# A change to a kernel

A Trainium2 kernel in Tile. Each change is traced through the code before it is run; then its result is given, and at the end why.

## The inputs

From the reference program:

~~~python
D_MODEL = 1024
BATCH = 1
SEQ = 2048
DEPTH = 2
DEC_BATCH = 8
DEC_SEQ = 8
PAST_LEN = 4096
PAGE_SIZE = 128
N_A = DEPTH // 2
N_B = DEPTH - N_A
D_RNN = D_MODEL
N_RNN_BLOCKS = 8
RNN_BLOCK = D_RNN // N_RNN_BLOCKS
CONV_W = 4
RGLRU_C = 8.0
N_HEADS = 16
HEAD_DIM = D_MODEL // N_HEADS
D_ATTN = N_HEADS * HEAD_DIM
Q_BLOCK = 128
EPS = 1e-6
kernel_name = "hawk_fox_yoco_step"
_drawn_inputs = setup_inputs
def setup_inputs(seed: int = 0) -> dict:
    key = jax.random.key(seed)
    ks = list(jax.random.split(key, 32))
    f32 = jnp.float32
    n_pages = PAST_LEN // PAGE_SIZE
    n_used = DEC_BATCH * n_pages
    n_pool = n_used + n_used // 4
    nrm = lambda k, s, sc: jax.random.normal(k, s, f32) * sc
    x_prompt = nrm(ks[0], (BATCH, SEQ, D_MODEL), 1.0)
    x_sample = nrm(ks[1], (DEC_BATCH, DEC_SEQ, D_MODEL), 1.0)
    b_f = jax.random.uniform(ks[2], (N_HEADS,), f32, 1.0, 6.0)
    cache_k = nrm(ks[3], (n_pool, PAGE_SIZE, N_HEADS, HEAD_DIM), 1.0)
    cache_v = nrm(ks[4], (n_pool, PAGE_SIZE, N_HEADS, HEAD_DIM), 1.0)
    cache_logf = jax.nn.log_sigmoid(nrm(ks[5], (n_pool, PAGE_SIZE, N_HEADS), 1.0) + b_f)
    state_rnn = nrm(ks[6], (N_A, DEC_BATCH, D_RNN), 0.5)
    state_conv = nrm(ks[7], (N_A, DEC_BATCH, CONV_W - 1, D_RNN), 1.0)
    page_table = jax.random.permutation(ks[8], n_pool)[:n_used].reshape(DEC_BATCH, n_pages).astype(jnp.int32)
    p_lam = jax.random.uniform(ks[9], (N_A, D_RNN), f32, 0.9, 0.999)
    return {
        "x_prompt": x_prompt,
        "x_sample": x_sample,
        "cache_k": cache_k,
        "cache_v": cache_v,
        "cache_logf": cache_logf,
        "state_rnn": state_rnn,
        "state_conv": state_conv,
        "page_table": page_table,
        "a_pre_norm": 1.0 + nrm(ks[10], (N_A, D_MODEL), 0.05),
        "a_post_norm": 1.0 + nrm(ks[11], (N_A, D_MODEL), 0.05),
        "a_w_in": nrm(ks[12], (N_A, D_MODEL, 2 * D_RNN), D_MODEL ** -0.5),
        "a_conv_w": nrm(ks[13], (N_A, CONV_W, D_RNN), CONV_W ** -0.5),
        "a_conv_b": nrm(ks[14], (N_A, D_RNN), 0.02),
        "a_w_ga": nrm(ks[15], (N_A, N_RNN_BLOCKS, RNN_BLOCK, RNN_BLOCK), RNN_BLOCK ** -0.5),
        "a_b_ga": nrm(ks[16], (N_A, D_RNN), 0.1),
        "a_w_gx": nrm(ks[17], (N_A, N_RNN_BLOCKS, RNN_BLOCK, RNN_BLOCK), RNN_BLOCK ** -0.5),
        "a_b_gx": nrm(ks[18], (N_A, D_RNN), 0.1),
        "a_lambda": jnp.log(p_lam) - jnp.log1p(-p_lam),
        "a_w_out": nrm(ks[19], (N_A, D_RNN, D_MODEL), D_RNN ** -0.5),
        "kv_norm": 1.0 + nrm(ks[20], (D_MODEL,), 0.05),
        "w_kv": nrm(ks[21], (D_MODEL, 2 * D_ATTN + N_HEADS), D_MODEL ** -0.5),
        "b_f": b_f,
        "b_pre_norm": 1.0 + nrm(ks[22], (N_B, D_MODEL), 0.05),
        "b_post_norm": 1.0 + nrm(ks[23], (N_B, D_MODEL), 0.05),
        "b_w_in": nrm(ks[24], (N_B, D_MODEL, 2 * D_ATTN), D_MODEL ** -0.5),
        "b_w_out": nrm(ks[25], (N_B, D_ATTN, D_MODEL), D_ATTN ** -0.5),
    }
def setup_inputs(seed=0):
    import zlib
    import numpy as np
    out = dict(_drawn_inputs(seed))
    spreads = {}
    factors = {}
    for name, (base, spread) in spreads.items():
        noise = np.random.default_rng([zlib.crc32(name.encode()), seed]).standard_normal(out[name].shape)
        drawn = base * np.exp(spread * noise) if base else spread * noise
        out[name] = __import__('jax').numpy.asarray(drawn.astype(out[name].dtype))
    for name, factor in factors.items():
        out[name] = (out[name] * factor).astype(out[name].dtype)
    return out
~~~

## The kernel

This version passes the check below. Parts that the changes do not touch are left out, as marked.

~~~python
# ... lines 1 to 4 stand in the diff
from concourse.bass import ds
from concourse.masks import make_identity
from concourse._compat import with_exitstack
F32 = mybir.dt.float32
F32R = mybir.dt.float32r
I32 = mybir.dt.int32
AF = mybir.ActivationFunctionType
ALU = mybir.AluOpType
AX = mybir.AxisListType
PSUM = bass.MemoryType.PSUM
DRAM = bass.MemoryType.DRAM
P = 128
D = 1024
KB = 8
SEQ = 2048
DB = 8
DS = 8
NSAMP = DB * DS
H = 16
HD = 64
NPG = 32
NPOOL = 320
NEG = -1.0e30
EPS = 1e-6
RSQRT_MAGIC = 1597463007.0
# ... lines 30 to 38 stand in the diff
OG = 1
NQ = 5
class Turns:
    def __init__(self, nc, pattern):
        table = {"V": nc.vector, "G": nc.gpsimd, "A": nc.scalar}
        self.engines = [table[c] for c in pattern]
        self.i = 0
    def __call__(self):
        e = self.engines[self.i % len(self.engines)]
        self.i += 1
        return e
def f(ap):
    return ap.bitcast(F32)
@with_exitstack
def tile_hawk_fox(
    ctx: ExitStack,
    tc: tile.TileContext,
    x_prompt, x_sample, cache_k, cache_v, cache_logf, state_rnn, state_conv, page_table,
    a_pre_norm, a_post_norm, a_w_in, a_conv_w, a_conv_b, a_w_ga, a_b_ga, a_w_gx, a_b_gx,
    a_lambda, a_w_out, kv_norm, w_kv, b_f, b_pre_norm, b_post_norm, b_w_in, b_w_out,
    y_p, y_s, k_p, v_p, logf_p, rnn_p, conv_p, k_s, v_s, logf_s, rnn_s, conv_s,
):
    nc = tc.nc
    V, A, G, T, S = nc.vector, nc.scalar, nc.gpsimd, nc.tensor, nc.sync
    def cp(eng, out, in_):
        if eng is A:
            A.copy(out, in_)
        elif eng is G:
# ... lines 67 to 94 left out
    def super_chunks(sizes, width):
        assert sum(sizes) == SEQ
        return [SC(i, sum(sizes[:i]), n, width) for i, n in enumerate(sizes)]
    sca, scb = super_chunks(CHUNKS_A, 384), super_chunks(CHUNKS_B, 512)
# ... lines 99 to 101 left out
    for s in sca:
        s.oh, s.ol = ({c0: dt_(f"o{x}{s.i}_{c0}", [D, C]) for c0, C in s.groups} for x in "hl")
    xh_d, xl_d = dt_("xhd", [D, CHUNKS_B[2]]), dt_("xld", [D, CHUNKS_B[2]])
    og_d = [dt_(f"ogd{qc}", [D, 512]) for qc in range(SEQ // 512)]
    x1s_d = dt_("x1s", [NSAMP, D])
    x1_d = dt_("x1", [SEQ, D])
    kth_d, ktl_d = dt_("kth", [D, SEQ]), dt_("ktl", [D, SEQ])
    qth_d, qtl_d = dt_("qth", [D, SEQ]), dt_("qtl", [D, SEQ])
    sg_d = dt_("sgd", [D, SEQ])
    v_d = dt_("vd", [SEQ, D])
    nc_d = dt_("ncd", [H, 4, SEQ])
    ks_d, vs_d = dt_("ksd", [NSAMP, D]), dt_("vsd", [NSAMP, D])
    qs_d = dt_("qsd", [2, DB, 32, 4, KB, DS])
    c_d = dt_("cd", [DB, 2, P, NPG, 8])
# ... lines 116 to 138 left out
    pt1 = ct("pt1", [1, DB * NPG], I32)
    S.dma_start(pt1[:, :], page_table.rearrange("b p -> (b p)").rearrange("(o n) -> o n", o=1))
    def sbuf(es, name, side=None):
        return es.enter_context(tc.tile_pool(name=name, bufs=1, side=side, reuse_waits="tile"))
    def banks(es, name, n):
        return es.enter_context(tc.tile_pool(name=name, bufs=n, space=PSUM, reuse_waits="tile"))
# ... lines 145 to 150 left out
    def rsqrt(ss, m, scale, post=None, w=1):
# ... lines 152 to 154 left out
        for it in range(3):
# ... lines 156 to 161 left out
            if it == 2 and post is not None:
# ... lines 163 to 180 left out
    lin = ExitStack()
    psum["dec"] = banks(ctx, "psd", 2)
    psum["mm"] = banks(lin, "mm0", 6)
    def prologue():
        with tc.tile_pool(name="pro", bufs=1, side="right") as pro:
            rows = pro.tile([43, D], F32, name="rows")
            S.dma_start(rows[0:1, :], a_pre_norm)
            S.dma_start(rows[1:5, :], a_conv_w[0])
            S.dma_start(rows[5:6, :], a_conv_b)
            S.dma_start(rows[6:7, :], a_b_ga)
            S.dma_start(rows[7:8, :], a_b_gx)
            S.dma_start(rows[8:9, :], a_lambda)
            S.dma_start(rows[9:10, :], kv_norm.rearrange("(o d) -> o d", o=1))
            S.dma_start(rows[10:11, :], b_pre_norm)
            S.dma_start(rows[11:35, :], state_conv[0].rearrange("b j d -> (b j) d"))
            S.dma_start(rows[35:43, :], state_rnn[0])
            tp = mmp()
            for k in range(KB):
                T.transpose(tp[:, k * 43:(k + 1) * 43], rows[:, k * P:(k + 1) * P], ident[:43, :43])
# ... lines 200 to 214 left out
            S.dma_start(wf[:, :, :], w_kv[:, 2 * D:2 * D + H].rearrange("(k p) m -> p k m", p=P))
# ... lines 216 to 219 left out
    def cache_sums(pro):
# ... lines 221 to 226 left out
        for b4 in range(2):
# ... lines 228 to 235 left out
            yield
# ... lines 237 to 243 left out
            yield
            for h in range(H):
                V.tensor_tensor_scan(cs[:, h, :], ones[:, :], lg[:, :, h], pre[:, h:h + 1], op0=ALU.mult, op1=ALU.add)
                if h % 4 == 3:
                    yield
            cT = pro.tile([P, 4, 2, NPG, 8], F32, name="cT", tag="cT", bufs=1)
            for g in range(4):
# ... lines 251 to 256 left out
                yield
            for b in range(4):
                for hg in range(2):
                    S.dma_start(c_d[b4 * 4 + b, hg], cT[:, b, hg])
    class Later:
        def __init__(self):
            self.t, self.q = 0, []
        def after(self, d, fn):
            self.q.append((self.t + d, fn))
# ... lines 266 to 278 left out
    def mm3(ps, lh, ll, rh, rl, nk):
        for k in range(nk):
            T.matmul(ps, lh(k), rh(k), start=(k == 0), stop=False)
            T.matmul(ps, lh(k), rl(k), start=False, stop=False)
            T.matmul(ps, ll(k), rh(k), start=False, stop=(k == nk - 1))
    stage, wkeep = ExitStack(), ExitStack()
    wpool = {"st": sbuf(stage, "stage", "right"), "ns": 2}
    wkept = sbuf(wkeep, "slots")
    wslots = [(wkept, 0), (wkept, 1), (wkept, 2), (wpool["st"], 3)]
    def wtile(k):
        pool, i = wslots.pop(0)
        wslots.append((pool, i))
# ... lines 291 to 293 left out
    class Weights:
        def __init__(self, parts, g=None):
            self.parts, self.g = parts, g
            self.st, self.t = [], []
        def fetch(self):
            kh = len(self.st)
            st = wpool["st"].tile([P, 4, 256], F32, name="wst", tag="wst", bufs=wpool["ns"])
            for col, src in self.parts:
                w = src.shape[1]
                S.dma_start(st[:, :, col:col + w], src[kh * 512:(kh + 1) * 512].rearrange("(k p) m -> p k m", p=P))
            self.st.append(st)
        def split(self):
            kh = len(self.t)
            wh, wl = wtile(4)
            st = self.st[kh]
            if self.g is None:
                cp(A, wh, st[:, :, :])
                tt(w_l(), wl, st[:, :, :], f(wh), ALU.subtract)
            else:
                for k in range(4):
                    gk = gv[:, kh * 4 + k, self.g:self.g + 1]
                    A.activation(wh[:, k, :], st[:, k, :], AF.Copy, scale=gk)
                    V.scalar_tensor_tensor(wl[:, k, :], st[:, k, :], gk, f(wh[:, k, :]), op0=ALU.mult, op1=ALU.subtract)
            self.t.append((wh, wl))
        def ready(self):
            while len(self.t) < 2:
                if len(self.st) == len(self.t):
# ... lines 321 to 327 left out
    class Feed:
        def __init__(self, todo):
            self.todo = [Weights(*a) for a in todo]
        def fetch(self):
            w = self.todo[0] if self.todo else None
            if w and len(w.st) < min(2, len(w.t) + wpool["ns"]):
                w.fetch()
        def split(self):
            w = self.todo[0] if self.todo else None
            if w and len(w.t) < len(w.st):
# ... lines 338 to 340 left out
    class Out:
        def __init__(self, src, slots):
            self.src, self.slots = src, slots
            self.raw, self.t = [], []
# ... lines 345 to 347 left out
        def fetch(self):
            j, q = divmod(len(self.raw), 4)
            if j < 2:
                raw = wpool["st"].tile([P, 2, 512], F32, name="wst", tag="wst", bufs=wpool["ns"])
                S.dma_start(raw[:, :, :], self.src[q * 256:(q + 1) * 256, j * 512:(j + 1) * 512].rearrange("(k p) m -> p k m", p=P))
                self.raw.append(raw)
        def split(self, n):
            while len(self.t) < n:
# ... lines 356 to 360 left out
                raw = self.raw[i]
                cp(A, wh, raw[:, :, :])
                tt(V, wl, raw[:, :, :], f(wh), ALU.subtract)
                self.t.append((wh, wl))
# ... lines 365 to 371 left out
    def sumsq(pool, srcs, m):
        parts = small.tile([P, 2], F32, name="sq2", tag="sq2")
        for i, src in enumerate(srcs):
            junk = pool.tile([P, 512], mybir.dt.bfloat16, name="junk", tag="junk")
            A.activation(junk[:m, :], src[:m, :], AF.Square, accum_out=parts[:m, i:i + 1])
# ... lines 377 to 386 left out
    class Norm0:
        def __init__(self, s, pool):
            self.s, self.pool = s, pool
            self.apreB = pool.tile([P, D], F32, name="apreB")
            self.xts, self.n = [], 0
            self.load(0)
            S.dma_start(self.apreB[:, :], a_pre_norm.broadcast_to([P, D]))
            for i in range(1, A0_BUFS):
                self.load(i)
        def load(self, i):
            if i < len(self.s.tiles):
                col, m, samp, tok = self.s.tiles[i]
                xt = self.pool.tile([P, D], F32, name="xt", tag="xt", bufs=A0_BUFS)
                S.dma_start(xt[:m, :], xs_flat if samp else xp_flat[tok:tok + m])
                self.xts.append(xt)
        def norm(self, n):
# ... lines 403 to 418 left out
            r = rsqrt(ss[:, :w], P, 1.0 / D, w=w)
# ... lines 420 to 423 left out
        def turned(self, xh, xl, todo):
            while todo:
# ... lines 426 to 431 left out
                yield done
    def phase_a1(s, xh, xl, a0, feed, wk, out, then, begin):
# ... lines 434 to 436 left out
        def front(n, c0, C, ups, us, up, W):
            so = sm if c0 == 0 else 0
# ... lines 439 to 445 left out
            if so:
                us8 = uc[:, :sm].rearrange("p (b q) -> p b q", b=DB)
# ... lines 448 to 451 left out
                cp(G, st_s[:, n, 0:24].rearrange("p (b j) -> p b j", b=DB), us[:, :, DS:])
            if s is sca[-1] and c0 == s.groups[-1][0]:
# ... lines 454 to 459 left out
        def gates(n, c0, C, uc, uh, ul, gh, gl):
# ... lines 461 to 469 left out
        def decay(n, c0, C, uc, tr, ti):
            a = wk.tile([P, mh], F32, name="a", tag="a", bufs=4)
            if c0 == 0:
                ws[n] = wk.tile([P, s.cols], F32, name="w", tag="w", bufs=2)
            w = ws[n][:, c0:c0 + C]
# ... lines 475 to 480 left out
        def scan(n, c0, C, a, w, ti, tg):
            so = sm if c0 == 0 else 0
            tt(G, ti[:, :C], ti[:, :C], w, ALU.mult)
            h = w
            if so:
                for b in range(DB):
# ... lines 487 to 492 left out
            if s is sca[-1] and c0 == s.groups[-1][0]:
# ... lines 494 to 499 left out
            S.dma_start(s.oh[c0][n * P:(n + 1) * P, :], f(oh[:, :C]))
            S.dma_start(s.ol[c0][n * P:(n + 1) * P, :], f(ol[:, :C]))
        pend, ready, scans = None, [], []
        def gated():
            n, c0, C, uc, uh, ul, tg, gh, gl = pend
            return (*gates(n, c0, C, uc, uh, ul, gh, gl),)
        def decayed(tr, ti):
            n, c0, C, uc, uh, ul, tg, gh, gl = pend
            a, w = decay(n, c0, C, uc, tr, ti)
            ready.append((n, c0, C, a, w, ti, tg))
            if n == KB - 1:
                A.activation(w, w, AF.Sqrt, scale=0.25)
                scans.append(ready.pop())
# ... lines 513 to 517 left out
        for n in range(KB):
            W = feed.take()
            gst = wk.tile([P, 2, P], F32, name="gst", tag="gst")
            S.dma_start(gst[:, 0, :], a_w_ga[0, n])
            S.dma_start(gst[:, 1, :], a_w_gx[0, n])
            gh = wk.tile([P, 2, P], F32R, name="gh", tag="gh", bufs=2)
# ... lines 524 to 526 left out
            for gi, (c0, C) in enumerate(s.groups):
                while covered < c0 + C:
                    covered = next(a0)
                so = sm if c0 == 0 else 0
                tn = C - so
                rh, rl = (lambda k: xh[:, k, c0:c0 + C]), (lambda k: xl[:, k, c0:c0 + C])
# ... lines 533 to 537 left out
                if so:
                    us = wk.tile([P, DB, 3 + DS], F32, name="us", tag="us")
                    cp(G, us[:, :, 0:3], gv[:, n, 11:35].rearrange("p (b j) -> p b j", b=DB))
                    A.copy(us[:, :, 3:], ups[:, :sm].rearrange("p (b q) -> p b q", b=DB))
                A.copy(up[:, 3:3 + tn], ups[:, so:C])
                uc, uh, ul = front(n, c0, C, ups, us, up, W)
# ... lines 544 to 554 left out
                pend = (n, c0, C, uc, uh, ul, tg, gh, gl)
# ... lines 556 to 561 left out
                elif gi == 0:
                    feed.fetch()
                    feed.fetch()
                else:
                    feed.split()
# ... lines 567 to 573 left out
    def states(s, pool):
        for st, cnt, done in ((st_s, 32, s.i == 0), (st_p, 4, s is sca[-1])):
            if not done:
                continue
            for j in range(2):
# ... lines 579 to 581 left out
                for k in range(4):
                    T.transpose(ps[:cnt, k * P:(k + 1) * P], st[:, j * 4 + k, :], ident[:, :])
# ... lines 584 to 590 left out
    def phase_a2(s, out, pool, put):
        lds, yps = {}, {}
        def load(i):
# ... lines 594 to 598 left out
            c0 = max(lo for lo, _ in s.groups if lo <= col)
            for t, d in ((oh, s.oh[c0]), (ol, s.ol[c0])):
                S.dma_start(f(t[:, :, :m]), d[:, col - c0:col - c0 + m].rearrange("(k p) t -> p k t", p=P))
            xt = pool.tile([P, D], F32, name="xt", tag="xt", bufs=4)
# ... lines 603 to 609 left out
        def post(i):
# ... lines 611 to 613 left out
            x1 = pool.tile([P, D], F32, name="x1", tag="x1", bufs=2)
            ss = sumsq(pool, y, m)
            r = rsqrt(ss[:m], m, 0.25 / D, post=0.5)
# ... lines 617 to 622 left out
            r2 = rsqrt(ss[:m], m, 1.0 / D)
# ... lines 624 to 634 left out
                for t, d in ((th, xh_d), (tl, xl_d)):
                    S.dma_start(d[:, dst[0]:dst[0] + m].rearrange("(k p) t -> p k t", p=P), f(t[:, :, :m]))
        apostB = None
        jobs = [(0, 0), (1, 0), (0, 1), (1, 1)] + [(i, j) for i in range(2, len(s.tiles)) for j in range(2)]
        load(0)
        load(1)
        apostB = pool.tile([P, D], F32, name="apostB")
        S.dma_start(apostB[:, :], a_post_norm.broadcast_to([P, D]))
        yield 0
        later.after(5, lambda: states(s, pool))
        for n, (i, j) in enumerate(jobs):
            if n == 1:
                out.split(8)
            product(i, j)
            later.tick()
            if j == 1:
                post(i)
# ... lines 652 to 658 stand in the diff
            pool = sbuf(es, f"b_{s.i}")
            def logf():
                zf = pool.tile([H, mx], F32, name="zf", tag="zf")
                for c0, nn in s.groups:
                    ps = tpp("z")
                    mm3(ps[:H, :nn], lambda k: wfh[:, k, :], lambda k: wfl[:, k, :],
                        lambda k: xh[:, k, c0:c0 + nn], lambda k: xl[:, k, c0:c0 + nn], KB)
                    V.tensor_copy(zf[:, c0:c0 + nn], ps[:H, :nn])
                    yield
                zps = tpp("zt")
                for i, (col, m, samp, tok) in enumerate(s.tiles):
                    T.transpose(zps[:m, i * H:(i + 1) * H], zf[:, col:col + m], ident[:H, :H])
                z = pool.tile([P, nt, H], F32, name="z", tag="z")
                e = pool.tile([P, nt, H], F32, name="ze", tag="ze")
                lf = pool.tile([P, nt, H], F32, name="lf", tag="lf")
                if sm:
                    G.memset(z[:, 0, :], 0.0)
                for i, (col, m, samp, tok) in enumerate(s.tiles):
                    tt(V, z[:m, i, :], zps[:m, i * H:(i + 1) * H], bfB[:m, :], ALU.add)
                yield
                V.scalar_tensor_tensor(e[:], z[:], -1.0, z[:], op0=ALU.mult, op1=ALU.max)
                A.activation(e[:], e[:], AF.Exp, scale=-1.0)
                yield
# ... lines 682 to 684 left out
                yield
# ... lines 686 to 690 left out
                for g0 in range(0, len(pts), 4):
# ... lines 692 to 701 left out
                    yield
                V.tensor_scalar(cf[:, :n4], cf[:, :n4], -1.0, 0.0, op0=ALU.mult, op1=ALU.add)
                for j in range(3):
                    c = pool.tile([H, mx], F32R, name="cpart", tag="zf")
                    V.tensor_copy(c[:, :n4], cf[:, :n4])
                    S.dma_start(nc_d[:, j, s.t0:s.t0 + n4], f(c[:, :n4]))
                    if j < 2:
                        tt(V, cf[:, :n4], cf[:, :n4], f(c[:, :n4]), ALU.subtract)
                    yield
                if sm:
                    sample_c(pool, lf)
            forget = logf()
            def keys(grp, cc, fb):
                w = len(grp) * P
                ps = tpp("kt")
                for j, (kf, tok) in enumerate(grp):
                    T.transpose(ps[:, j * P:(j + 1) * P], kf[:, fb * P:(fb + 1) * P], ident[:, :])
                th = pool.tile([P, 512], F32R, name="kth", tag="fth", bufs=2)
                tl = pool.tile([P, 512], F32R, name="ktl", tag="ftl", bufs=2)
                evac_pair(th[:, :w], tl[:, :w], ps[:, :w])
                r0 = cc * 256 + fb * P
# ... lines 723 to 732 stand in the diff
                    mm3(ps[:m, :256], lambda k: xh[:, k, col:col + m], lambda k: xl[:, k, col:col + m],
                        W.h(0, 256), W.l(0, 256), KB)
                    kf = pool.tile([P, 256], F32, name="kf", tag="kf", bufs=nk)
                    A.copy(kf[:m, :], ps[:m, :256])
                    sl = slice(cc * 256, (cc + 1) * 256)
                    dst = (ks_flat if samp else kp_flat[tok:tok + m]) if isk else (vs_flat if samp else vp_flat[tok:tok + m])
# ... lines 739 to 744 stand in the diff
                            for fb in range(2):
                                later.after(2 + fb, lambda grp=kfs, cc=cc, fb=fb: keys(grp, cc, fb))
                            kfs = []
                    else:
                        S.dma_start(v_d[tok:tok + m, sl], kf[:m, :])
                    later.tick()
                    if i == nt - 1 or i == 0:
                        feed.fetch()
                    if i >= 1:
# ... lines 754 to 765 stand in the diff
                            lambda k: xh[:, k, c0:c0 + nn], lambda k: xl[:, k, c0:c0 + nn], KB)
# ... lines 767 to 773 stand in the diff
                            V.scalar_tensor_tensor(tl[:, :nn], ps[:, :nn], 0.125, f(th[:, :nn]),
                                                   op0=ALU.mult, op1=ALU.subtract)
                            S.dma_start(qth_d[r * P:(r + 1) * P, pt:pt + w], f(th[:, so:nn]))
                            S.dma_start(qtl_d[r * P:(r + 1) * P, pt:pt + w], f(tl[:, so:nn]))
                            if so:
                                for hl, t in ((0, th), (1, tl)):
                                    for qd in range(4):
                                        S.dma_start(qs_d[hl, :, :, qd, r, :].rearrange("b j q -> j b q"),
                                                    f(t[qd * 32:(qd + 1) * 32, :so]).rearrange("j (b q) -> j b q", b=DB))
                        else:
                            tg = pool.tile([P, 512], F32, name="tgb", tag="tgb", bufs=2)
                            A.activation(tg[:, :nn], ps[:, :nn], AF.Tanh, scale=0.5)
                            V.scalar_tensor_tensor(tg[:, :nn], tg[:, :nn], 1.0, ps[:, :nn], op0=ALU.add, op1=ALU.mult)
                            S.dma_start(sg_d[r * P:(r + 1) * P, pt:pt + w], tg[:, so:nn])
# ... lines 788 to 798 stand in the diff
    def sample_c(pool, lf):
        lb = pool.tile([NSAMP, NSAMP], F32, name="lb")
        G.memset(lb[:, :], 1.0)
        lb3 = lb[:, :].rearrange("p (b q) -> p b q", b=DB)
        G.affine_select(lb3, lb3, pattern=[[-DS, DB], [0, DS]], compare_op=ALU.is_ge, fill=0.0, base=0,
                        channel_multiplier=1)
        G.affine_select(lb3, lb3, pattern=[[DS, DB], [1, DS]], compare_op=ALU.is_ge, fill=0.0, base=0,
                        channel_multiplier=-1)
        ps = mmp("cn")
        T.matmul(ps[:NSAMP, :H], lb[:, :], lf[:NSAMP, 0, :], start=True, stop=True)
        cn = pool.tile([NSAMP, H], F32, name="cn")
        V.tensor_copy(cn[:, :], ps[:NSAMP, :H])
        S.dma_start(cn_d[:, :], cn[:, :])
    def drain(gen):
        for _ in gen:
            pass
    def chain(*gens):
        for g in gens:
            yield from g
    class Side:
        def __init__(self, gen):
            self.gen, self.spent, self.live = gen, 0.0, True
        def upto(self, cost):
            while self.live and self.spent < cost:
                try:
# ... lines 824 to 840 stand in the diff
        G.affine_select(maskN[:, :], maskN[:, :], pattern=[[1, DS]], compare_op=ALU.is_ge, fill=NEG, base=0,
                        channel_multiplier=-1)
        amask = pool.tile([P, 4], F32, name="amask")
        G.memset(amask[:, :], 0.0)
        for q in range(4):
            G.memset(amask[q * 32:(q + 1) * 32, q:q + 1], 1.0)
        sel = pool.tile([P, 64], F32, name="sel")
        tt(V, sel[:, :], ident[:, 0:64], ident[:, 64:128], ALU.add)
        qst = pool.tile([P, 4, 4, P], F32R, name="qst")
        G.memset(f(qst[:, :, :, :]), 0.0)
        last, qbs = [], {}
        def bank(name):
            return psum["dec"].tile([P, 512], F32, name=name, tag="d", bufs=2)
        def pages(cache, rows, b, hg, g):
            with ExitStack() as order:
                if len(last) >= 2:
                    order.enter_context(tc.issue_after(last[-2]))
                regs = nc.values_load_multi_w_load_instructions(
# ... lines 859 to 872 stand in the diff
            return out
        def fetch_q(b):
            qb = [pool.tile([P, 4, KB, DS], F32R, name=f"qb{hl}", tag=f"qb{hl}", bufs=2) for hl in range(2)]
            for hl in range(2):
                for a in range(4):
                    S.dma_start(f(qb[hl][a * 32:(a + 1) * 32]), qs_d[hl, b])
            qbs[b] = qb
        def place_q(b, hg, pr):
            qb = qbs[b]
            qv = qst[:, pr].rearrange("p x (a h l q) -> p x a h l q", a=4, h=2, l=2)
            for h2 in range(2):
                for hl in range(2):
                    G.tensor_tensor(
                        qv[:, h2 * 2:h2 * 2 + 2, :, h2, hl, :],
                        f(qb[hl][:, h2 * 2:h2 * 2 + 2, hg * 4 + pr, :]).unsqueeze(2).to_broadcast([P, 2, 4, DS]),
                        amask[:, :].unsqueeze(1).unsqueeze(3).to_broadcast([P, 2, 4, DS]), op=ALU.mult)
        def fetch_c(b, hg):
            ctl = pool.tile([P, NP1, 8], F32, name="ctl", tag="ctl")
            S.dma_start(ctl[:, :NPG, :], c_d[b, hg])
# ... lines 892 to 911 stand in the diff
                    o += n
                cp(A, kth[:, :npg, :], ktr[:, :npg, :])
                tt(k_l(), ktl[:, :npg, :], ktr[:, :npg, :], f(kth[:, :npg, :]), ALU.subtract)
                return kth, ktl
            def scores(g, pr, npg, kth, ktl):
                sp = bank("dS")
                for x in range(4):
                    xs = slice(x * 32, x * 32 + 32)
                    T.matmul(sp[:, :npg * 32], qst[:, pr, x, :], kth[:, :npg, xs], start=(x == 0), stop=False)
                    T.matmul(sp[:, :npg * 32], qst[:, pr, x, :], ktl[:, :npg, xs], start=False, stop=(x == 3))
                dl.after(1, lambda: merge(g, pr, npg, sp))
            def merge(g, pr, npg, sp):
                st = pool.tile([P, 9, 32], F32, name="dst", tag="dst", bufs=2)
                V.transpose(st[:, :npg, :].rearrange("p n x -> p (n x)"), sp[:, :npg * 32])
                sv = st[:, :npg, :].rearrange("p n (h l q) -> p n h l q", h=2, l=2)
                so = sx[:, g * 8:g * 8 + npg, pr * 16:(pr + 1) * 16].rearrange("p n (h q) -> p n h q", h=2)
                tt(V, so, sv[:, :, :, 0, :], sv[:, :, :, 1, :], ALU.add)
                if pr == 3:
                    sg_ = sx[:, g * 8:g * 8 + npg, :].rearrange("p n (h q) -> p n h q", h=8)
                    tt(G, sg_, sg_, ctl[:, g * 8:g * 8 + npg, :].unsqueeze(3).to_broadcast([P, npg, 8, DS]), ALU.subtract)
                    if npg > 8:
                        sn = sx[:, NPG, :].rearrange("p (h q) -> p h q", h=8)
                        tt(G, sn, sn, maskN[:, :].unsqueeze(1).to_broadcast([P, 8, DS]), ALU.add)
                    dl.after(1, lambda: V.tensor_reduce(
                        gmx[:, g, :], sx[:, g * 8:g * 8 + npg, :].rearrange("p n x -> p x n"), axis=AX.X, op=ALU.max))
            for g in range(4):
                raws = pages(cache_k, ks_d, b, hg, g)
                npg = sum(n for _, n in raws)
                for pr in range(4):
                    kth, ktl = prep(raws, npg, pr)
                    dl.after(2, lambda g=g, pr=pr, npg=npg, kth=kth, ktl=ktl: scores(g, pr, npg, kth, ktl))
                    dl.tick()
                    yield QK
            vraws = [pages(cache_v, vs_d, b, hg, 0)]
            while dl.q:
                dl.tick()
                yield HOP
            mx = pool.tile([P, 64], F32, name="dmx", tag="dmx")
            V.tensor_reduce(mx[:, :], gmx[:, :, :].rearrange("p g x -> p x g"), axis=AX.X, op=ALU.max)
            yield HOP
# ... lines 952 to 957 left out
            yield HOP
# ... lines 959 to 961 left out
            tt(V, sx[:, :, :], sx[:, :, :], mb[:, :].unsqueeze(1).to_broadcast([P, NP1, 64]), ALU.subtract)
            yield HOP
            A.activation(sx[:, :, :], sx[:, :, :], AF.Exp)
            yield HOP
            sm_ = pool.tile([P, 64], F32, name="dsm", tag="dsm")
            V.tensor_reduce(sm_[:, :], sx[:, :, :].rearrange("p n x -> p x n"), axis=AX.X, op=ALU.add)
            yield HOP
# ... lines 969 to 973 left out
            op, sx_ = bank("dO"), sx
            def products(i, n, raw, r):
                for d in range(n):
                    for a in range(2):
                        c = ((i + d) % 2 * 2 + a) * 32
                        T.matmul(op[c:c + 32, :256], sx_[:, i + d, a * 32:(a + 1) * 32], raw[:, r + d, a * 256:(a + 1) * 256],
                                 start=(i + d < 2), stop=(i + d >= NP1 - 2))
            nxt = turns[it + 1] if it + 1 < len(turns) else None
            i = 0
            for g in range(4):
                for raw, npg in (vraws[0] if g == 0 else pages(cache_v, vs_d, b, hg, g)):
                    for r in range(0, npg, 2):
                        n = min(2, npg - r)
                        dl.after(2, lambda i=i, n=n, raw=raw, r=r: products(i, n, raw, r))
                        if i == 2:
                            total()
                        if nxt and i == 4:
                            if nxt[1] == 0:
                                fetch_q(nxt[0])
                            ctl = fetch_c(*nxt)
                        if nxt and i >= 16 and i % 4 == 0 and i < 32:
                            place_q(nxt[0], nxt[1], (i - 16) // 4)
                        i += n
                        dl.tick()
                        yield n * PV
            dl.flush()
            def result(op=op, rb=rb, b=b, hg=hg):
                ob = pool.tile([P, 256], F32, name="ob", tag="ob")
                A.copy(ob[:, :], op[:, :256])
                def pick():
                    sp = bank("dres")
                    for pr in range(4):
                        T.matmul(sp[:, pr * 16:(pr + 1) * 16], ob[:, pr % 2 * P:(pr % 2 + 1) * P], sel[:, pr * 16:(pr + 1) * 16],
                                 start=True, stop=True)
                    for h2 in range(2):
# ... lines 1009 to 1011 left out
                        tt(V, oTs[hp, hg * 4:(hg + 1) * 4, b * DS:(b + 1) * DS], pv[:, :, h2, :], rv[:, :, h2, :], ALU.mult)
# ... lines 1013 to 1015 left out
    def attention(es):
        pool = sbuf(es, "att")
# ... lines 1018 to 1023 left out
        for i in range(NQ):
            qb = pool.tile([68, 512], F32R, name=f"qbt{i}")
            G.memset(f(qb[64:68, :]), 1.0)
            qbs.append(qb)
# ... lines 1028 to 1034 left out
        for i in range(2):
            vvs.append(pool.tile([P, 16, HD], F32, name=f"vvt{i}"))
# ... lines 1037 to 1050 left out
        def load_unit(u):
            h, qc = units[u]
            assert u < done[2] + NQ
# ... lines 1054 to 1059 left out
        def top(u, j, ck):
# ... lines 1061 to 1066 left out
            ps = ps3.tile([P, 512], F32, name="sx", tag="sx", bufs=2)
# ... lines 1068 to 1075 left out
        def tops(u):
# ... lines 1077 to 1079 left out
            def row():
                ps = ps3.tile([P, 512], F32, name="mps", tag="sx", bufs=2)
# ... lines 1082 to 1087 left out
        def finish(u, ops, acc):
            h, qc = units[u]
            pr, h2 = divmod(h, 2)
# ... lines 1091 to 1099 left out
            accs.append((qc, acc))
# ... lines 1101 to 1103 left out
            if u >= len(units) - 4:
                later.after(5, lambda oT=[oTs_[qc]]: norm(pr, sums, qc, 1, oT))
            elif u % 8 == 7:
                later.after(5, lambda oT=[oTs_[c] for c in range(4)]: norm(pr, sums, 0, 4, oT))
        def total(h2, sums, todo):
            ps = ps3.tile([P, 512], F32, name="tot", tag="sx", bufs=2)
# ... lines 1110 to 1112 left out
            rows = slice(0, P) if len(todo) == 4 else slice(qc * 32, (qc + 1) * 32)
            A.copy(cs[rows, :], ps[rows, :])
# ... lines 1115 to 1117 left out
        def norm(pr, sums, q0, n, oT):
# ... lines 1119 to 1126 left out
            def gate(qc, sg):
                ps = ps3.tile([P, 512], F32, name="rp", tag="sx", bufs=2)
# ... lines 1129 to 1131 left out
                S.dma_start(og_d[qc][pr * P:(pr + 1) * P, :], sg[:, :])
            def fetch(qc):
                sg = pool.tile([P, 512], F32, name="sgt", tag="sgt", bufs=2)
                S.dma_start(sg[:, :], sg_d[pr * P:(pr + 1) * P, qc * 512:(qc + 1) * 512])
# ... lines 1136 to 1158 left out
        for _ in range(3):
            later.tick()
            yield 300
        ops = acc = None
        pair = []
        for u, (h, qc) in enumerate(units):
            for k in range(nks[u]):
# ... lines 1166 to 1169 left out
                ps = ps3.tile([P, 512], F32, name="st", tag="st", bufs=2)
# ... lines 1171 to 1181 left out
                pair.append((k, lo, p))
# ... lines 1183 to 1203 left out
                yield 4.1 * (512 - lo) * 0.42 + (done[0] - before) * 213
        later.flush()
    rows = [(NSAMP, None, x1s_d[:, :], ys_flat)]
    rows += [(P, t, x1_d[t:t + P], yp_flat[t:t + P]) for t in range(SEQ - P, -1, -P)]
    proj = {}
    def project_ready(es):
        pool = sbuf(es, "projw", "right")
        proj["g"] = pool.tile([P, D], F32, name="bpostB")
        S.dma_start(proj["g"][:, :], b_post_norm.broadcast_to([P, D]))
        out = proj["out"] = Out(b_w_out[0], 0).place(pool)
        with ExitStack() as st:
            wpool["st"], wpool["ns"] = sbuf(st, "projs", "right"), 2
            out.fetch()
            out.fetch()
            for i in range(8):
                yield 2000
                out.split(i + 1)
    def project(es):
        bpostB, out = proj["g"], proj["out"]
        pool, nb = sbuf(es, "proje", "right"), 1
        raws, lds, xs = {}, {}, {}
        def load(i):
            if i >= lim:
                return
            m, t, res, _ = rows[i]
            og = pool.tile([P, KB, P], F32, name="ogT", tag="ogT", bufs=nb)
            if t is None:
# ... lines 1231 to 1233 left out
            x1 = pool.tile([P, D], F32, name="x1", tag="x1", bufs=nb)
            S.dma_start(x1[:m, :], res)
            raws[i], xs[i] = og, x1
        def split(i):
            if i >= lim:
                return
            m = rows[i][0]
# ... lines 1241 to 1246 left out
        def post(i, yps):
            m, t, res, dst = rows[i]
            x1 = xs.pop(i)
            y = pool.tile([P, D], F32, name="yo", tag="yo", bufs=nb)
            ss = sumsq(pool, yps, m)
            r = rsqrt(ss[:m], m, 0.25 / D, post=0.5)
            for j in range(2):
                sl = slice(j * 512, (j + 1) * 512)
                V.scalar_tensor_tensor(y[:m, sl], yps[j][:m, :], r[:m, 0:1], bpostB[:m, sl], op0=ALU.mult, op1=ALU.mult)
                tt(V if i == len(rows) - 1 and j == 1 else G, y[:m, sl], y[:m, sl], x1[:m, sl], ALU.add)
                if i == len(rows) - 1:
                    S.dma_start(dst[:, sl], y[:m, sl])
            if i < len(rows) - 1:
                S.dma_start(dst, y[:m, :])
        for first, lim in ((0, EARLY), (EARLY, len(rows))):
            if first:
                yield
                pool, nb = sbuf(es, "proj"), 2
            for i in range(first, first + nb):
                load(i)
            split(first)
            load(first + nb)
            for i in range(first, lim):
                yps = []
                for j in range(2):
                    ps = mmp("y") if first else psum["dec"].tile([P, 512], F32, name="y", tag="d", bufs=2)
                    out.product(ps, rows[i][0], j, *lds[i])
                    yps.append(ps)
                    if j == 0 and nb > 1:
                        split(i + 1)
                post(i, yps)
                if nb == 1:
# ... lines 1279 to 1286 stand in the diff
            ex = ExitStack()
            xh, xl = alloc_x(sbuf(ex, f"xa_{s.i}"), s.cols)
            feed = Feed([(a_in[n],) for n in range(KB)])
            feed.fetch()
            feed.fetch()
            def turnover():
# ... lines 1293 to 1306 stand in the diff
    es0, es1, xe0, te0, pe0, wo = (ExitStack() for _ in range(6))
    a00 = Norm0(sca[0], sbuf(es0, "a0_0", "right"))
    todo = a00.norm(2)
    prologue()
    out = Out(a_w_out[0], 4)
    x0, a2 = [], []
    def turn0():
        es0.close()
        a2.append(phase_a2(sca[0], out, sbuf(te0, "a2_0", "right"), lambda g: (*x0, g)))
        out.place(sbuf(wo, "wo_0", "right"))
    recur(sca[0], a00, todo, out, turn0, lambda: next(a2[0]))
# ... lines 1318 to 1334 stand in the diff
    lim, end = scb[1].g0, scb[1].g0 + scb[1].cols
    def turn1():
        es1.close()
        a2.append(phase_a2(sca[1], out, sbuf(te1, "a2_1", "right"),
                           lambda g: (*x1, g - lim) if g < end else (g - end,)))
        out.place(sbuf(wo, "wo_1", "right"))
    recur(sca[1], a01, todo, out, turn1, lambda: next(a2[0]))
    xpool = sbuf(xe1, "xb1")
    x1.extend(alloc_x(xpool, scb[1].cols))
    drain(a2[0])
    wo.close()
    wslots[:] = [w for w in wslots if w[0] is wkept]
    gen = shared(scb[1], x1, 9)
    steps(gen, 6)
    te1.close()
# ... lines 1350 to 1360 stand in the diff
        for j in range(4):
            S.dma_start(f(t[:, :, j * P:(j + 1) * P]), d[:, j * P:(j + 1) * P].rearrange("(k p) t -> p k t", p=P))
    side.along(shared(scb[2], x2, 9), share)
    xe1.close()
    wkeep.close()
    lin.close()
    psum["att"] = banks(att, "psa", 6)
    side.along(attention(att), share)
    side.upto(1e12)
    pj = project(last)
    next(pj)
    att.close()
    psum["mm"] = banks(last, "mm2", 6)
    drain(pj)
    last.close()
_INS = ["x_prompt", "x_sample", "cache_k", "cache_v", "cache_logf", "state_rnn", "state_conv", "page_table",
        "a_pre_norm", "a_post_norm", "a_w_in", "a_conv_w", "a_conv_b", "a_w_ga", "a_b_ga", "a_w_gx", "a_b_gx",
        "a_lambda", "a_w_out", "kv_norm", "w_kv", "b_f", "b_pre_norm", "b_post_norm", "b_w_in", "b_w_out"]
_OUTS = [(1, 2048, 1024), (8, 8, 1024), (1, 2048, 16, 64), (1, 2048, 16, 64), (1, 2048, 16), (1, 1, 1024),
         (1, 1, 3, 1024), (8, 8, 16, 64), (8, 8, 16, 64), (8, 8, 16), (1, 8, 1024), (1, 8, 3, 1024)]
def build(inputs):
    import numpy as _np
    import concourse.bacc as _bacc
    import concourse.tile as _tile
    from concourse import mybir as _mybir
    nc = _bacc.Bacc("TRN2", target_bir_lowering=False, num_devices=1)
    arrays, args = {}, []
    for name in _INS:
        a = _np.ascontiguousarray(inputs[name])
        arrays[f"in_{name}_dram"] = a
        args.append(nc.dram_tensor(f"in_{name}_dram", a.shape, _mybir.dt.from_np(a.dtype), kind="ExternalInput").ap())
    for i, shape in enumerate(_OUTS):
        args.append(nc.dram_tensor(f"out_{i}_dram", shape, F32, kind="ExternalOutput").ap())
# ... lines 1394 to 1396 left out
def kernel(**inputs):
    from concourse.bass_utils import run_bass_kernel_spmd as _run
# ... lines 1399 to 1401 left out
~~~

## The check

Each version is built for the chip and then run in the instruction-level simulator with its race detector on. The run must end, and the outputs must be finite and agree with the reference within bounds. A version can fail by a data race, a semaphore race, a deadlock, NaN or inf, wrong values, a read of memory that it has not written, or a refusal by the build. The simulator fills memory that was never written with NaN and refuses most reads of bytes that still belong to an earlier tile. Tile gives a tile its slot at its first write; tiles of one tag take their slots in the order in which the code first writes them, while other ready work may be reordered; a deadlock over slots is found when the kernel is built.

## Change 1, to the kernel above

~~~diff
--- before.py
+++ after.py
@@ -1,4 +1,5 @@
 from contextlib import ExitStack
+from itertools import islice
 import concourse.bass as bass
 import concourse.tile as tile
 from concourse import mybir
@@ -30,9 +31,12 @@
 CHUNKS_A = (1024, 1024)
 A0_BUFS = 4
 CHUNKS_B = (1024, 512, 512)
+B_ORDER = [("k", 0)] + [("q", c) for c in range(4)] + [("k", 1), ("v", 0), ("v", 1), ("k", 2), ("k", 3), ("v", 2), ("v", 3)]
+B_ORDER += [("g", c) for c in range(4)]
 SHARE = 1.4
 LEAD = 12
 EARLY = 3
+FIRST = 2
 NACC = 5
 NP = 3
 ADD = "G"
@@ -652,7 +656,7 @@
                 load(i + 2)
                 later.after(3, lambda i=i: finish(i))
             yield 24 * 216
-    def phase_b(s, x, feed, nk, extra):
+    def phase_b(s, x, feed, nk):
         xh, xl = x
         sm, mx, nt = s.samp, s.cols, len(s.tiles)
         with ExitStack() as es:
@@ -723,10 +727,9 @@
                 tk = grp[0][1]
                 S.dma_start(kth_d[r0:r0 + P, tk:tk + w], f(th[:, :w]))
                 S.dma_start(ktl_d[r0:r0 + P, tk:tk + w], f(tl[:, :w]))
-            for c in range(8):
+            def token_major(kind, cc):
                 W = feed.take()
-                isk = c < 4
-                cc = c if isk else c - 4
+                isk = kind == "k"
                 kfs = []
                 for i, (col, m, samp, tok) in enumerate(s.tiles):
                     ps = mmp("kv")
@@ -739,6 +742,7 @@
                     S.dma_start(dst[:, sl], kf[:m, :])
                     if samp:
                         S.dma_start((ks_d if isk else vs_d)[:, sl], kf[:m, :])
+                        known.add((kind, cc))
                     elif isk:
                         kfs.append((kf, tok))
                         if len(kfs) == 4 or i == nt - 1:
@@ -754,12 +758,11 @@
                         feed.split()
                         feed.fetch()
                     next(forget, None)
-                    next(extra, None)
                     yield 24 * 109
-            for c in range(8):
+            def feature_major(kind, cc):
                 W = feed.take()
                 for fb in range(2):
-                    r = (c * 2 + fb) % KB
+                    r = cc * 2 + fb
                     for c0, nn in s.groups:
                         ps = mmp("qg")
                         mm3(ps[:, :nn], W.h(fb * P, (fb + 1) * P), W.l(fb * P, (fb + 1) * P),
@@ -767,7 +770,7 @@
                         so = sm if c0 == 0 else 0
                         pt = s.t0 + c0 + so - sm
                         w = nn - so
-                        if c < 4:
+                        if kind == "q":
                             th = pool.tile([P, 512], F32R, name="qth", tag="fth", bufs=2)
                             tl = pool.tile([P, 512], F32R, name="qtl", tag="ftl", bufs=2)
                             A.mul(th[:, :nn], ps[:, :nn], 0.125)
@@ -788,11 +791,14 @@
                             if so:
                                 cp(G, sgs[:, r, :], tg[:, :so])
                         later.tick()
+                        next(forget, None)
                         feed.fetch()
                         if fb == 1 or c0 > 0:
                             feed.split()
                             feed.fetch()
                         yield 24 * nn * 0.42
+            for kind, cc in B_ORDER:
+                yield from (token_major if kind in "kv" else feature_major)(kind, cc)
             later.flush()
             for _ in forget:
                 pass
@@ -824,17 +830,18 @@
                     self.spent += next(self.gen)
                 except StopIteration:
                     self.live = False
-        def along(self, gen, share):
+        def along(self, gen, share, n=None):
             start, cost = self.spent, 0.0
-            for c in gen:
+            for c in islice(gen, n):
                 cost += c
                 self.upto(start + cost * share)
     NP1 = NPG + 1
     SP = mybir.EngineType.SP
     k_l = Turns(nc, "VG")
     QK, PV, HOP = 900.0, 255.0, 300.0
-    DEC = 16 * (16 * QK + 33 * PV + 10 * HOP)
-    def decode(es):
+    TURN = 16 * QK + 33 * PV + 10 * HOP
+    known = set()
+    def decode(es, turns, nraw, nktr, nk, nsx):
         pool = sbuf(es, "dec", "right")
         maskN = pool.tile([P, DS], F32, name="maskN")
         G.memset(maskN[:, :], 0.0)
@@ -859,14 +866,15 @@
                     pt1[0:1, b * NPG + g * 8:b * NPG + g * 8 + 8], engines=[SP], min_val=0, max_val=NPOOL - 1)[1]
             out = []
             for t in range(2):
-                raw = pool.tile([P, 4, 512], F32, name="raw", tag="raw", bufs=3)
+                raw = pool.tile([P, 4, 512], F32, name="raw", tag="raw", bufs=nraw)
                 for i in range(4):
                     d = S.dma_start(raw[:, i, :], cache[ds(regs[t * 4 + i], 1), :, hg * 8:(hg + 1) * 8, :]
                                     .rearrange("o k h d -> (o k) (h d)"))
                 out.append((raw, 4))
             last.append(d.ins)
             if g == 3:
-                raw = pool.tile([P, 4, 512], F32, name="raw", tag="raw", bufs=3)
+                assert known >= {("k" if rows is ks_d else "v", hg * 2 + c) for c in range(2)}
+                raw = pool.tile([P, 4, 512], F32, name="raw", tag="raw", bufs=nraw)
                 G.memset(raw[:, 0, :], 0.0)
                 S.dma_start(raw[:DS, 0, :], rows[b * DS:(b + 1) * DS, hg * 512:(hg + 1) * 512])
                 out.append((raw, 1))
@@ -892,20 +900,19 @@
             G.memset(ctl[:, NPG, :], 0.0)
             S.dma_start(ctl[:DS, NPG, :], cn_d[b * DS:(b + 1) * DS, hg * 8:(hg + 1) * 8])
             return ctl
-        turns = [(b, hg) for b in range(DB) for hg in range(2)]
-        fetch_q(0)
-        ctl = fetch_c(0, 0)
+        fetch_q(turns[0][0])
+        ctl = fetch_c(*turns[0])
         for pr in range(4):
-            place_q(0, 0, pr)
+            place_q(*turns[0], pr)
         dl = Later()
         for it, (b, hg) in enumerate(turns):
-            sx = pool.tile([P, NP1, 64], F32, name="sx", tag="sx", bufs=2)
+            sx = pool.tile([P, NP1, 64], F32, name="sx", tag="sx", bufs=nsx)
             gmx = pool.tile([P, 4, 64], F32, name="gmx", tag="gmx")
             def prep(raws, npg, pr):
                 cs = slice(pr * P, (pr + 1) * P)
-                ktr = pool.tile([P, 9, P], F32, name="ktr", tag="ktr", bufs=2)
-                kth = pool.tile([P, 9, P], F32R, name="dkth", tag="dkth", bufs=3)
-                ktl = pool.tile([P, 9, P], F32R, name="dktl", tag="dktl", bufs=3)
+                ktr = pool.tile([P, 9, P], F32, name="ktr", tag="ktr", bufs=nktr)
+                kth = pool.tile([P, 9, P], F32R, name="dkth", tag="dkth", bufs=nk)
+                ktl = pool.tile([P, 9, P], F32R, name="dktl", tag="dktl", bufs=nk)
                 o = 0
                 for raw, n in raws:
                     V.transpose(ktr[:, o:o + n, :], raw[:, :n, cs])
@@ -1279,8 +1286,8 @@
                     split(i + 1)
                 load(i + nb + 1)
     a_in = [[(0, a_w_in[0, :, n * P:(n + 1) * P]), (P, a_w_in[0, :, D + n * P:D + (n + 1) * P])] for n in range(KB)]
-    b_in = [([(0, w_kv[:, c * 256:(c + 1) * 256])], 9) for c in range(8)]
-    b_in += [([(0, b_w_in[0, :, c * 256:(c + 1) * 256])], 10) for c in range(8)]
+    b_cols = {"k": (w_kv, 0, 9), "v": (w_kv, D, 9), "q": (b_w_in[0], 0, 10), "g": (b_w_in[0], D, 10)}
+    b_in = [([(0, src[:, c0 + c * 256:c0 + (c + 1) * 256])], g) for kind, c in B_ORDER for src, c0, g in [b_cols[kind]]]
     def recur(s, a0, todo, out, then, begin):
         with ExitStack() as ek:
             wk = sbuf(ek, f"a1_{s.i}")
@@ -1293,14 +1300,13 @@
                 ex.close()
                 then()
             phase_a1(s, xh, xl, a0.turned(xh, xl, todo), feed, wk, out, turnover, begin)
-    def shared(s, x, nk, extra=iter(())):
+    def shared(s, x, nk):
         with ExitStack() as es:
-            if s.i > 0:
-                wpool["st"], wpool["ns"] = sbuf(es, f"wb_{s.i}"), 1
+            wpool["st"], wpool["ns"] = sbuf(es, f"wb_{s.i}"), 1
             feed = Feed(b_in)
             feed.fetch()
             feed.fetch()
-            yield from phase_b(s, x, feed, nk, extra)
+            yield from phase_b(s, x, feed, nk)
     def steps(gen, n):
         for _ in range(n):
             next(gen)
@@ -1318,17 +1324,28 @@
     x0.extend(alloc_x(sbuf(xe0, "xb0"), scb[0].cols))
     drain(a2[0])
     wo.close()
-    gen = shared(scb[0], x0, 13)
+    turns = [(b, hg) for b in range(DB) for hg in range(2)]
+    wslots[:] = [w for w in wslots if w[0] is wkept]
+    gen = shared(scb[0], x0, 10)
     steps(gen, 6)
     te0.close()
+    stage.close()
     for _ in cache_sums(sbuf(pe0, "past", "right")):
         steps(gen, 1)
     pe0.close()
-    steps(gen, 60)
+    steps(gen, 15)
+    dec = ExitStack()
+    side = Side(decode(dec, turns[:FIRST], 2, 1, 2, 1))
+    side.along(gen, FIRST * TURN / 320000, 143 - 20)
+    side.upto(1e12)
+    dec.close()
+    wst = sbuf(stage, "stage2", "right")
     a01 = Norm0(sca[1], sbuf(es1, "a0_1", "right"))
     todo = a01.norm(3)
     drain(gen)
     xe0.close()
+    wpool["st"], wpool["ns"] = wst, 2
+    wslots.append((wst, 3))
     xe1, te1, wo = ExitStack(), ExitStack(), ExitStack()
     out = Out(a_w_out[0], 4)
     x1, a2 = [], []
@@ -1350,11 +1367,11 @@
     stage.close()
     dec, att, last = ExitStack(), ExitStack(), ExitStack()
     def beside():
-        yield from decode(dec)
+        yield from decode(dec, turns[FIRST:], 3, 2, 3, 2)
         dec.close()
         yield from project_ready(last)
     side = Side(beside())
-    share = SHARE * DEC / (1024 / 128 * 24 * 4112 * 0.42 + 950000)
+    share = SHARE * (16 - FIRST) * TURN / (1024 / 128 * 24 * 4112 * 0.42 + 950000)
     side.along(gen, share)
     x2 = alloc_x(xpool, scb[2].cols)
     for t, d in zip(x2, (xh_d, xl_d)):
~~~

### Trace

1. Hunks, in order.
 - `islice` is imported; `B_ORDER` and `FIRST = 2` are new.
 - `phase_b` loses `extra`. Its two loops become `token_major(kind, cc)` and `feature_major(kind, cc)`, run in `B_ORDER`; `known.add` is added at the sample tile; `next(forget, None)` is added in `feature_major`.
 - `Side.along` gets `n`. `TURN` replaces `DEC`; `known = set()`.
 - `decode` takes `turns, nraw, nktr, nk, nsx`, the slot counts of tags `raw`, `ktr`, `dkth`/`dktl` and `sx`. An assert on `known` is added.
 - `b_in` is rebuilt from `B_ORDER`. `shared` always opens `wb_{i}` with `ns` 1.
 - Driver: `nk` 13 becomes 10; `stage` closes early; a first decode of two turns runs with `2, 1, 2, 1`; `stage2` is opened; the second decode runs with `3, 2, 3, 2`.

2. Do the weights match the order? `b_in` walks `B_ORDER` with `b_cols`: k at column 0 of `w_kv`, v at D, q at 0 and g at D of `b_w_in[0]`. Formerly v was c 4 to 7, i.e. 1024 = D, and g likewise. `feed.take()` pops in the same order. `r = cc * 2 + fb` equals the old `(c*2+fb) % 8`. These agree.

3. Is `known` satisfied, and are `qs_d` and `cn_d` written before the first decode reads them? Chunk 0 has 1024 + 64 = 1088 columns, so 9 tiles; at width 512, three groups are assumed (the class `SC` is left out). k0 gives 9 yields and each q gives 6. Steps before decode: 6 + 20 (`cache_sums`: per b4, 1 + 1 + 4 + 4 printed yields) + 15 = 41. k0 ends at 9 and q3 at 33, so all `qs_d` writes are traced; k1 is at its eighth tile, so its sample tile (tile 0) is in `known`. `logf` needs about a dozen `next` calls before `sample_c` writes `cn_d`, well below 41 at one per step. `c_d` is complete when `cache_sums` ends. The reads are traced after the writes.

4. Could the assert fire later? The share is 2·25815/320000, about 0.161. The V pages with g == 3 come at a side cost of about 23500, i.e. 146k of `gen` cost; v1's sample tile comes about 11 steps (29k) after the start. K of hg = 1 reaches g == 3 at about 36600, i.e. 227k; k3's sample tile comes at about 76k. V of hg = 1 falls after `gen` is exhausted. The assert holds.

5. Does `islice(gen, 143 - 20)` leave `gen` in a bad state? The total is about 72 + 48 = 120 yields and 41 are spent, so `gen` simply ends inside `along`. Its `ExitStack`s close `b_0`, then `wb_0`; the later `drain(gen)` does nothing. Harmless.

6. Does `kf` with `nk` 10 hold? `keys` for k1's tiles 5 to 8 runs 2 and 3 ticks after being queued. The allocations in between are v0's first tiles, 9 and 10 positions after k1's tile 0, and they take the slots of positions −1 and 0. Tiles 5 to 8 would be reused only at positions 15 to 18. This closes.

7. Now the slot counts of the first decode: `decode(dec, turns[:FIRST], 2, 1, 2, 1)`, so `nraw` = 2, `nktr` = 1, `nk` = 2, `nsx` = 1. `pages` writes `for t in range(2): raw = pool.tile(... tag="raw", bufs=nraw)`, and then, `if g == 3`, one more `raw` of the same tag, written by `G.memset(raw[:, 0, :], 0.0)` and the DMA of `rows`. The list then holds three tiles, R1, R2 and R3, in a tag of two slots. Before, `bufs=3` held exactly that.
 - g = 0: R1 and R2 take both slots. `prep` for pr 0 to 3 transposes both; after pr = 3 they are released. g = 1 and g = 2 go likewise, serialised but live.
 - g = 3: R1 and R2 take the two slots. R3's first write, the memset, needs a slot, so it waits for the release of R1.

8. When is R1 released? A release depends on all accessors of the tile. R1's accessors include `V.transpose(ktr[:, o:o + n, :], raw[:, :n, cs])` for pr = 0, 1, 2 and 3, since `for raw, n in raws` runs in every `prep`. So R3's memset waits for the pr = 3 transpose of R1.

9. Can the pr = 3 transpose of R1 run without R3? It writes the `ktr` of pr = 3. Tag `ktr` has one slot, so the `ktr` of pr = 0 must be released first. That tile's accessors include the transpose of R3 into its ninth block, and `cp(A, kth[:, :npg, :], ktr[:, :npg, :])` with `npg` = 9, which reads that block. Both need R3's data, hence R3's memset. The cycle is: R3 memset → release of R1 → pr = 3 transpose → `ktr` slot → pr = 0 transpose of R3 → R3 memset.

10. Can reordering break the cycle? Every edge is a data dependence or a slot dependence, and tiles of one tag take slots in code order. Reordering other ready work leaves all the edges in place. Even a second `ktr` slot would still need pr = 0's release before pr = 2. Is the path reached? `for g in range(4)` reaches g = 3 in the first turn (0, 0), with `rows is ks_d`. It is certain.

11. Remaining places. On the V side, g = 3 also asks for three tiles, but R1's `products` do not need R3, so that slot would free itself. With `nsx` 1, the next turn's `sx` waits for the previous turn's `products`, which `dl.flush()` puts before it. The PSUM tag `d` keeps two banks. In SBUF the first decode saves 8192 + 4608 + 9216 + 8448 = 30464 bytes a partition against the other shape, while `x0` is 36864 bytes wider than a 512-column x. The whole sum cannot be formed from the printed lines, so a refusal for space is possible but not shown. `stage2` and `wslots` are set after `gen` has ended and before chunk A1 uses them.

12. Weighing. The steps on order, `known` and `kf` close. The `raw` tag with two slots for three simultaneously live tiles closes a cycle on every schedule, and a cycle over slots is found at the build. A space refusal is only a possibility. The forecast is a deadlock.

Verdict before the run: it deadlocks (chance of passing: 4 in 100).

### Result

The version deadlocked.

~~~text
DeadlockException: Deadlock detected!
Tile ctl_8352 (needed by I-8354, InstMemset from kernel.py::900) is waiting for a slot of tag 'ctl' (without tag= or offset=, a tile's tag is its name) of pool 'dec' (bufs=1); all of that tag's slots are held by ctl_6139.
Tile raw_7545 (needed by I-7546, InstMemset from kernel.py::878) is waiting for a slot of tag 'raw' (without tag= or offset=, a tile's tag is its name) of pool 'dec' (bufs=2); all of that tag's slots are held by raw_7535, raw_7540.
Tile ktr_7624 (needed by I-7627, InstStreamTranspose from kernel.py::918) is waiting for a slot of tag 'ktr' (without tag= or offset=, a tile's tag is its name) of pool 'dec' (bufs=1); all of that tag's slots are held by ktr_7548.
Tile gst_12077 (needed by I-12078, InstDMACopy from kernel.py::525) is waiting for a slot of tag 'gst' (without tag= or offset=, a tile's tag is its name) of pool 'a1_1' (bufs=1); all of that tag's slots are held by gst_11770.
Tile gh_11773 (needed by I-11775, InstTensorScalarPtr from kernel.py::71) is waiting for a slot of tag 'gh' (without tag= or offset=, a tile's tag is its name) of pool 'a1_1' (bufs=2); all of that tag's slots are held by gh_11007, gh_11466.
If the tiles on a line above must be live at the same time, raise bufs= for their tag or give some of them another tag.
  line 1416, in kernel: nc, arrays = build(inputs)
  line 1411, in build: with _tile.TileContext(nc, schedule_with_timeline_sim=True) as tc:
~~~

## Trying a fix

Steps 7 to 9 found this fault. The message's raw_7545, written by the memset I-7546, is R3; raw_7535 and raw_7540 are R1 and R2 in `bufs=2`; ktr_7624 waits behind ktr_7548, pr = 0's tile, with `bufs=1`. A repair must give R3 a slot of its own, at the least space.

~~~diff
--- before.py
+++ after.py
@@ -875,5 +875,8 @@
             if g == 3:
                 assert known >= {("k" if rows is ks_d else "v", hg * 2 + c) for c in range(2)}
-                raw = pool.tile([P, 4, 512], F32, name="raw", tag="raw", bufs=nraw)
+                if nraw > 2:
+                    raw = pool.tile([P, 4, 512], F32, name="raw", tag="raw", bufs=nraw)
+                else:
+                    raw = pool.tile([P, 1, 512], F32, name="rawn", tag="rawn", bufs=1)
                 G.memset(raw[:, 0, :], 0.0)
                 S.dma_start(raw[:DS, 0, :], rows[b * DS:(b + 1) * DS, hg * 512:(hg + 1) * 512])
~~~

With `nraw` 2 the sample rows get tag `rawn`, so their memset no longer waits for R1, and pr = 0 can finish and free `ktr`. The V tile at g = 3 waits only for the earlier K transposes. Readers touch block 0 alone. The cost is 2048 bytes a partition in the first decode, against 8192 for a third `raw`. The second decode keeps its shape. The left-out sizes leave a space refusal, or a hidden second fault, as the main risk. Chance of passing: 77 in 100.

The patched version was refused by the build.

~~~text
ValueError: Not enough space for pool "dec" with 67.625 kb per partition, max_allocated=0 in MemoryType.SB. There was 67.15625 kb per partition left
  Pool allocated at kernel.py:146
  line 1419, in kernel: nc, arrays = build(inputs)
  line 1415, in build: tile_hawk_fox(tc, *args)
~~~

### A second try, on top of the first

The run shows that the deadlock no longer stops the build, but the first patch fell short on space. The message asks 67.625 kb for pool `dec` with 67.15625 kb left. `rawn` holds [P, 1, 512] F32, 2 kb, so without it the pool took 65.625 kb and fitted; the excess is 0.46875 kb, or 480 bytes. The left pools open beside it include `b_0`, whose `kf` takes ten slots of 256 F32, 1 kb each, set by `shared(scb[0], x0, 10)`. One fewer supplies the space. `keys` reads tiles 1 to 4 by about tile 6, and tiles 5 to 8 by about the second tile after them (the body of `tick` is left out, so likely), so six slots are enough and nine suffice. The decode's own slots need no cut.

~~~diff
--- before.py
+++ after.py
@@ -1330,5 +1330,5 @@
     turns = [(b, hg) for b in range(DB) for hg in range(2)]
     wslots[:] = [w for w in wslots if w[0] is wkept]
-    gen = shared(scb[0], x0, 10)
+    gen = shared(scb[0], x0, 9)
     steps(gen, 6)
     te0.close()
~~~

Nine `kf` slots shrink `b_0` by 1 kb, leaving 68.15625 kb for the 67.625 kb of `dec`. Position 9 reuses the sample tile's slot, and position 10 that of tile 1, whose `keys` calls are already traced, so no wait closes on itself. The extra tag still breaks the first cycle. The remaining risks are a later pool, `stage2` or `a0_1`, that does not fit, and a fault that both messages hid. Chance of passing: 82 in 100.

The patched version passed the check.

The pass confirms both hunks together: the patch cures the fault for the check, and was not run on a chip. It gives up one `kf` slot. The second try's "the deadlock no longer stops the build" was not shown then: the refusal came inside `tile_hawk_fox(tc, *args)`, before ordering; only the pass shows it. "Must give R3 a slot" is too strong: four `ktr` slots would likely also free R1. The second try's count of six `kf` slots rests on the left-out body of `tick`; the pass shows only that nine suffice.

## Why change 1 failed

The deciding rule is the release after all accessors, from the Tile notes: a tile's slot is free only when each of its readers and writers is done. The kernel before the change protected these lines with `bufs=3` for `raw`.

The refusal for space came from the first patch, not from change 1. All open SBUF pools draw on the same bytes of a partition, so a tag added to `dec` has to fit beside the slots of `b_0`; before the change there was one decode, and its `dec` was first used beside chunk 1 of `phase_b`.

On a chip. The build stops while the instructions are being ordered, so no program exists and nothing reaches a chip.

The trace in hindsight. The forecast was right, and steps 7 to 9 decided it; the message shows the `raw` and `ktr` waits that step 9 derived.

Step 3 rested on the left-out class `SC` for three groups and on a rough count of `logf`. The space doubt of step 11 is settled. The failing version reached the ordering of instructions, so its pools fitted, but with less than 2 kb to spare beside `dec`. The patched version keeps the four slot counts of the first decode, adds 2048 bytes a partition for `rawn`, drops 1024 for one `kf` slot, and builds. It also passes with the same `known` assert and the same weight order, which supports steps 2 to 4.

To carry over. When a tag's slots are lowered, or another tile is put in it, count for that tag the tiles that one consumer loop needs live together, conditional extra tiles such as the `if g == 3` one included, and check whether an earlier tile's release depends on the tile still waiting for a slot.
